# A change to a kernel

A Trainium2 kernel in raw Bass. Each change is traced through the code before it is run; then its result is given, and at the end why.

## The inputs

From the reference program:

~~~python
D_MODEL = 1024
BATCH = 1
SEQ = 256
DEPTH = 2
DEC_BATCH = 8
DEC_SEQ = 1
PAST_LEN = 2048
PAGE_SIZE = 128
N_AB = (DEPTH + 1) // 2
N_C = DEPTH // 2
D_A = D_MODEL // 2
A_GROUPS = 8
CONV_W = 3
HEAD_B = 64
D_B = D_MODEL // 2
H_B = D_B // HEAD_B
R_DECAY = 64
R_AAA = 64
R_GATE = 128
P_B = 3 * D_B + R_DECAY + R_AAA + R_GATE
P_AB = 3 * D_A + P_B
GN_EPS = 64e-5
D_C = D_MODEL
CHUNK = 128
C_GROUPS = 8
C_GROUP_CH = D_C // C_GROUPS
N_EXPERTS = 64
TOP_K = 8
N_GROUPS = 8
TOPK_GROUPS = 4
EXPERTS_PER_GROUP = N_EXPERTS // N_GROUPS
D_EXPERT = 256
D_SHARED = 256
ROUTE_SCALE = 2.5
EPS = 1e-6
kernel_name = 'hybrid_conv_rwkv7_gmlp_moe_adaln_step'
~~~

The reference program's inputs, by name, type and shape:

~~~text
x_prompt: float32 [1, 256, 1024]
x_sample: float32 [8, 1, 1024]
c_prompt: float32 [1, 1024]
c_sample: float32 [8, 1024]
state_conv: float32 [1, 8, 2, 512]
state_shift: float32 [1, 8, 1792]
state_wkv: float32 [1, 8, 8, 64, 64]
w_mod: float32 [2, 1024, 6144]
b_mod: float32 [2, 6144]
norm_g: float32 [2, 4, 1024]
ab_w_in: float32 [1, 1024, 3328]
ab_conv_w: float32 [1, 3, 512]
ab_mu: float32 [1, 1792]
ab_w0: float32 [1, 512]
ab_w_decay_up: float32 [1, 64, 512]
ab_a0: float32 [1, 512]
ab_a_up: float32 [1, 64, 512]
ab_g_up: float32 [1, 128, 512]
ab_k_k: float32 [1, 512]
ab_k_a: float32 [1, 512]
ab_r_k: float32 [1, 8, 64]
ab_gn_g: float32 [1, 512]
ab_gn_b: float32 [1, 512]
ab_w_out: float32 [1, 1024, 1024]
gm_w_in: float32 [1, 1024, 2048]
gm_b_in: float32 [1, 2048]
gm_ln_g: float32 [1, 1024]
gm_ln_b: float32 [1, 1024]
gm_w_s: float32 [1, 8, 128, 128]
gm_b_s: float32 [1, 8, 128]
gm_w_out: float32 [1, 1024, 1024]
moe_w_router: float32 [2, 1024, 64]
moe_b_router: float32 [2, 64]
moe_w_gate: float32 [2, 64, 1024, 256]
moe_w_up: float32 [2, 64, 1024, 256]
moe_w_down: float32 [2, 64, 256, 1024]
moe_ws_gate: float32 [2, 1024, 256]
moe_ws_up: float32 [2, 1024, 256]
moe_ws_down: float32 [2, 256, 1024]
~~~

## The kernel

This version passes the check below. Parts that the changes do not touch are left out, as marked.

~~~python
from contextlib import ExitStack
import numpy as np
import concourse.bass as bass
from concourse import mybir
F32 = mybir.dt.float32
ALU = mybir.AluOpType
ACT = mybir.ActivationFunctionType
AX = mybir.AxisListType
P = 128
D = 1024
DT = D // P
NPR, NSA = 256, 8
T = NPR + NSA
NSEQ = 1 + NSA
DA = DB = 512
H, HD = 8, 64
QT = DB // P
PB = 3 * DB + 256
PBT = PB // P
PROJ = 3 * DA + PB
PROJT = PROJ // P
CH = 64
NCH = NPR // CH
NE, DE = 64, 256
NG, TOPG = 8, 4
TR = T // 3
EPS, GN_EPS = 1e-6, 64e-5
ROUTE_SCALE = 2.5
BIG = 1e30
EMH = float(np.exp(-0.5))
NSMALL = 20
UNIT = 2048
MSLOTS = 5
ESLOTS = 12
ONE = 1
CAP = 64
MAXR = -(-T // CAP)
MOD_FIRST = 4
PROJ_ORDER = [12, 6, 7, 8, 9, 10, 11, 0, 1, 4, 5, 2, 3]
PROJ_TILE = [2 * u + i for u in PROJ_ORDER for i in range(2)]
MOD_PROJ = [[MOD_FIRST + u] for u in range(13)]
MOD_LATE = MOD_FIRST + sum(len(x) for x in MOD_PROJ)
NPAIR = NE // 2
EBODY = 4
NTURN = NPAIR // EBODY
PU = 6
RU = NPAIR * PU
SEL_R = NPAIR + 2
GAT_R = SEL_R // 2 * 16
XT_R = 2 * (NPAIR + 1)
CB_R = DT * (NPAIR + 1)
C_ID, C_ONE, C_BLK, C_UPS, C_UPI, C_LOS, C_LV0T, C_LV, C_S4 = 0, 128, 256, 384, 512, 640, 768, 896, 896 + 6 * 128
C_TRI = C_S4 + NSEQ
C_IOTA = C_TRI + 64
C_TOK = C_IOTA + T
C_UPT = C_TOK + 3
C_UPF = C_UPT + P
NCONST = C_UPF + P
# ... lines 59 to 84 left out
def build(nc, ins, outs):
# ... lines 86 to 91 left out
    vec_scratch = nc.dram_tensor("vec_scratch", (NSA, 6, DB), F32).ap()
    out_scratch = nc.dram_tensor("out_scratch", (NSA * H, HD), F32).ap()
    with ExitStack() as ctx:
        def sb(name, shape):
            return ctx.enter_context(nc.sbuf_tensor(name, shape, F32))
        def sem(name):
            return ctx.enter_context(nc.semaphore(name))
# ... lines 99 to 102 left out
        K = sb("K", [P, NCONST])
# ... lines 104 to 114 left out
        psum = ctx.enter_context(nc.psum_tensor("psum", [P, 8, 512], F32))
# ... lines 116 to 123 left out
            def __init__(self, base, size):
                self.base, self.at, self.size = base, 0, size
            def take(self, *shape):
                n = int(np.prod(shape))
                v = self.base[:, self.at:self.at + n]
                self.at += n
                assert self.at <= self.size, self.at
                if len(shape) == 2:
                    v = v.rearrange("p (a b) -> p a b", a=shape[0])
                if len(shape) == 3:
                    v = v.rearrange("p (a b c) -> p a b c", a=shape[0], b=shape[1])
                return v
# ... lines 136 to 150 left out
        PC = side_mem[:, 0:16].rearrange("p (c q) -> p c q", c=NCH)
# ... lines 152 to 166 left out
        XY = flat(26, 34)[:, 0:2048].rearrange("p (m h t) -> p m h t", m=2, h=H)
        X = XY[:, 0]
        Y = (XY[:, 1], flat(52, 56)[:, 0:1024].rearrange("p (h t) -> p h t", h=H))
        Z = flat(34, 38)[:, 0:1024].rearrange("p (h t) -> p h t", h=H)
# ... lines 171 to 187 left out
        ACT_NORMS, DVE_NORMS = (2, 4, 6), (0, 1, 3, 5, 7)
        def squares(k):
            return arena[:, 12 * T:20 * T].rearrange("p (c t) -> p c t", c=DT) if k == 1 else hT
# ... lines 191 to 224 left out
        S = {}
        def signals(*names):
            for n in names:
                S[n] = sem(n)
# ... lines 229 to 247 left out
        h_rows = [nc.dram_tensor(f"h_rows{l}", (T, D), F32).ap() for l in range(2)]
        nrounds = ctx.enter_context(nc.sbuf_tensor("nrounds", [P, 2], mybir.dt.int32))
        rounds = sb("rounds", [P, 2])
        slot_idx = ctx.enter_context(nc.sbuf_tensor("slot_idx", [P, 4], mybir.dt.uint32))
        so_tok = s_tmp[0:NSA].rearrange("p i j -> p (i j)")[:, 0:DB]
        def gram_bank(g):
            return g % 4 if g < 4 or 10 <= g < 14 else 4 + g % 2 if g < 10 else 4 + g % 4
# ... lines 255 to 261 left out
        def half_units(k):
            for u in (2 * k, 2 * k + 1):
                mod_unit.append(len(mix_units))
                mix_units.append(("mod", wm[u // 24, :, :, u % 24 * 256:(u % 24 + 1) * 256], DT))
# ... lines 266 to 274 left out
        U_ABO = len(mix_units)
# ... lines 276 to 278 left out
        def shared_units(l):
            mix_units.append(("shg", moe_ws_gate[l].rearrange("(p c) f -> p c f", c=DT), DT))
            mix_units.append(("shu", moe_ws_up[l].rearrange("(p c) f -> p c f", c=DT), DT))
            mix_units.append(("shd", moe_ws_down[l].rearrange("(p j) n -> p j n", j=2), 2))
# ... lines 283 to 292 left out
        U_GMI, U_GMO = N0, N0 + 8
        U_SH = (N0 - 3, N1 - 3)
        def mix_view(n):
            kind, src, a = mix_units[n]
            return ring[:, n % MSLOTS, :].rearrange("p (a n) -> p a n", a=a)
        def eslot(j):
            return (j + PU) % ESLOTS
        block = ctx.enter_context(nc.Block())
        @block.sync
        def _(sp):
            def load(dst, src, s):
                sp.dma_start(dst, src).then_inc(S[s], 16)
# ... lines 305 to 308 left out
            def wait_used(n):
                kind, l = mix_units[n][0], int(n >= N0)
                if kind == "mod":
                    sp.wait_ge(S["mod_mm"], mod_unit.index(n) + 1)
                elif kind == "proj":
                    sp.wait_ge(S["proj_mm"], 2 * (proj_unit.index(n) + 1))
                elif kind == "gmi":
                    sp.wait_ge(S["z_mm1"], 2 * (n - U_GMI + 1))
                elif kind in ("abo", "gmo"):
                    sp.wait_ge(S["out_mm"], 8 * (l + 1))
                elif kind in ("shg", "shu"):
                    sp.wait_ge(S["sh_mm"], 2 * l + (1 if kind == "shg" else 2))
                else:
                    sp.wait_ge(S["shd_mm"], 8 * (l + 1))
            def mix_load(n):
                if n >= MSLOTS:
                    wait_used(n - MSLOTS)
                sp.dma_start(mix_view(n), mix_units[n][1]).then_inc(mload[n % MSLOTS], 16)
# ... lines 327 to 341 left out
            def expert_load(l, pair2, j):
                sp.dma_start(ring[:, eslot(j), :], expert_src(l, pair2 + (j // PU * 2 + j % 2), j % PU // 2)).then_inc(eload[eslot(j)], 16)
            def experts(l, last):
# ... lines 345 to 359 left out
                if l == 0:
                    sp.wait_ge(S["unit_used"], end * RU + ONE)
            def expert_src(l, e, kind):
                w = (moe_w_gate, moe_w_up, moe_w_down)[kind]
                src = w[l, e] if isinstance(e, int) else w[l, bass.ds(e, 1)].rearrange("o a b -> (o a) b")
                return src.rearrange("(p c) n -> p (c n)", p=P)
            def free_slots(l):
                for j in range(PU):
                    expert_load(l, 0, j)
                expert_load(l, 0, PU + MSLOTS)
# ... lines 370 to 383 left out
            def load(dst, src, s):
                pool.dma_start(dst, src).then_inc(S[s], 16)
# ... lines 386 to 433 left out
            def step(i):
                n[0] += 1
                i.then_inc(S["pool_step"], 1)
                pool.wait_ge(S["pool_step"], n[0])
# ... lines 438 to 441 left out
            def row_sums(out):
                for n in (32, 16, 8, 4, 2):
                    step(nc.gpsimd.tensor_tensor(t[:, :, 0:n], t[:, :, 0:n], t[:, :, n:2 * n], ALU.add))
                step(nc.gpsimd.tensor_tensor(out, t[:, :, 0], t[:, :, 1], ALU.add))
# ... lines 446 to 473 left out
                def gather(jj, count):
                    pool.wait_ge(S["idx"], count)
                    pool.sem_inc(S["gather_go"], 1)
                    pool.indirect_dma_start(xg[jj % 2].rearrange("p c d -> p (c d)"), None, h_rows[l],
                                            bass.IndirectOffsetOnAxis(slot_idx[:, jj:jj + 1], 0)).then_inc(S["gat_" + "ab"[jj % 2]], 16)
                def first_pairs(r):
                    for j in range(2):
                        if not isinstance(r, int):
                            pool.wait_ge(S["xt_mm"], r * XT_R)
                        gather(j, r * SEL_R + (j + 1))
# ... lines 484 to 508 left out
        def _(pe):
            def mm(out, lhsT, rhs, start=True, stop=True):
                return nc.tensor.matmul(out, lhsT, rhs, start=start, stop=stop)
            def tr(out, in_):
                return nc.tensor.transpose(out, in_, ident[0:in_.shape[0], 0:in_.shape[0]])
            def arrived(n):
                pe.wait_ge(mload[n % MSLOTS], 16 * (n // MSLOTS + 1))
            def sum_squares(k):
                for c in range(DT):
                    if k in ACT_NORMS:
                        pe.wait_ge(S["sq_act"], DT * ACT_NORMS.index(k) + c + 1)
                    else:
                        pe.wait_ge(S["sq_ready"], DT * DVE_NORMS.index(k) + c + 1)
                    last = mm(psum[:, 7, 0:T], ones, squares(k)[:, c, :], c == 0, c == DT - 1)
                last.then_inc(S["ss_mm"], 1)
# ... lines 524 to 528 left out
            def mod_turn(g):
                pe.wait_ge(S["mod_row"], 2 * (g + 1))
                if g >= 1:
                    pe.wait_ge(S["mod_set"], g)
                for c in range(DT):
                    last = mm(psum[:, 7, c * NSEQ:(c + 1) * NSEQ], mrow[:, c::DT], K[:, C_S4:C_S4 + NSEQ])
                last.then_inc(S["mod_tr"], 1)
            def mod_half(k):
                if k >= 1:
                    pe.wait_ge(S["mod_row"], k)
                if k % 2 == 0 and k not in (0, MOD_FIRST):
                    mod_turn(k // 2 - 1)
                for u in (2 * k, 2 * k + 1):
# ... lines 542 to 651 left out
            def side(a, h, t):
                return a[:, h if a.shape[1] == H else h // 2, t * P:(t + 1) * P]
            def gram_products(t, m):
                for hh in range(2):
                    g = t * 10 + m * 2 + hh
                    if 6 <= g < 10:
                        pe.wait_ge(S["gram_sb"], g - 1)
                    elif g >= 18:
                        pe.wait_ge(S["gram_sb"], g - 3)
                    for h in range(4 * hh, 4 * hh + 4):
                        last = mm(psum[:, gram_bank(g), (h % 4) * P:(h % 4 + 1) * P], side(pairs[m][0], h, t), side(pairs[m][1], h, t))
                    last.then_inc(S["gram_mm"], 1)
            def level_z(t, k):
                for hh in range(2):
                    n = t * 10 + (k - 1) * 2 + hh
                    if n >= 2:
                        pe.wait_ge(S["xy"], n - 1)
                    for h in range(4 * hh, 4 * hh + 4):
                        last = mm(psum[:, 2 * hh, (h % 4) * P:(h % 4 + 1) * P], L1[:, h, :], Y[t][:, h, :])
                    last.then_inc(S["z_mm"], 1)
            def level_d(t, k):
                for hh in range(2):
                    pe.wait_ge(S["z_sb"], t * 10 + (k - 1) * 2 + hh + 1)
                    for h in range(4 * hh, 4 * hh + 4):
                        last = mm(psum[:, 2 * hh, (h % 4) * P:(h % 4 + 1) * P], X[:, h, :], Z[:, h, :])
                    for h in range(4 * hh, 4 * hh + 4):
                        if k == 5:
                            break
                        last = mm(psum[:, 2 * hh + 1, (h % 4) * P:(h % 4 + 1) * P], Z[:, h, :], X[:, h, :])
                    last.then_inc(S["d_mm"], 1)
            def chunk_rhs(c):
                t, p0, par = c // 2, 64 * (c % 2), c % 2
                if c >= 1:
                    pe.wait_ge(S["s_sb"], c)
                for h in range(H):
                    o = psum[p0:p0 + 64, 6, h * 64:(h + 1) * 64]
                    if c >= 1:
                        mm(o, Az[:, h, c * CH:(c + 1) * CH], S0T[:, h // 2, :], True, False)
                    last = mm(o, L2T[:, h, p0:p0 + 64], Vz[:, par, t, h * 64:(h + 1) * 64], c == 0, True)
                last.then_inc(S["rhs_mm"], 1)
            def chunk_u(c):
                pe.wait_ge(S["rhs_sb"], c + 1)
                p0 = 64 * (c % 2)
                for h in range(H):
                    last = mm(psum[p0:p0 + 64, 7, h * 64:(h + 1) * 64], Y[c // 2][:, h, p0:p0 + 64], rhs_s[:, h * 64:(h + 1) * 64])
                last.then_inc(S["u_mm"], 1)
# ... lines 698 to 742 left out
            chunk_rhs(1)
            level_z(1, 3)
            chunk_u(1)
            level_d(1, 3)
            chunk_out(1)
            level_z(1, 4)
            pe.wait_ge(S["s_sb"], 2)
            gram_products(1, 2)
            level_d(1, 4)
            gram_products(1, 3)
            level_z(1, 5)
            gram_products(1, 4)
            level_d(1, 5)
            pe.wait_ge(S["gram_sb"], 20)
            pe.wait_ge(S["xy"], 20)
            for c in (2, 3):
                chunk_rhs(c)
                chunk_u(c)
                chunk_out(c)
            pe.wait_ge(S["s_sb"], NCH)
            for q in range(QT):
                last = tr(psum[0:64, 0, q * P:(q + 1) * P], S0T[:, q, :])
            last.then_inc(S["wkv_tr"], 1)
            pe.wait_ge(S["samp_in"], 16)
            for q in range(QT):
                last = tr(psum[:, 1, q * NSA:(q + 1) * NSA], so_tok[:, q * P:(q + 1) * P])
            last.then_inc(S["samp_tr"], 1)
            pe.wait_ge(S["wkv_sb"], 1)
            pe.wait_ge(S["samp_sb"], 1)
            for q in range(QT):
                last = mm(psum[:, q, 0:T], blk, outT[:, q, :])
            last.then_inc(S["gn_mm"], 1)
            arrived(U_ABO)
            arrived(U_ABO + 1)
            def mixer_a_part(tiles):
                for m in tiles:
                    for q in range(QT):
                        mm(psum[:, 4 + m, 0:T], mix_view(U_ABO + q // 2)[:, q % 2, m::DT], y_a[:, q, :], q == 0, False)
            mixer_a_part((0, 1))
            pe.wait_ge(S["gn_c"], 1)
            for q in range(QT):
                last = mm(psum[:, q, 0:T], blk, tmp[:, q, :])
            last.then_inc(S["gn_mm"], 1)
            mixer_a_part((2, 3))
            def output_product(l, u0, rhs):
                for u in range(4):
                    arrived(u0 + u)
                def add(m, sources):
                    for q in sources:
                        if l == 1 and m == 0:
                            pe.wait_ge(S["sg_ready"], q + 1)
                        last = mm(psum[:, (m + 4) % 8, 0:T], mix_view(u0 + q // 2)[:, q % 2, m::DT], rhs[:, q, :], q == 0, q == 7)
                    return last
                if l == 0:
                    pe.wait_ge(S["yab_ready"], 1)
                    for m in range(4):
                        add(m, (4, 5))
                    pe.wait_ge(S["yab_ready"], 2)
                for m in range(DT):
                    add(m, (6, 7) if l == 0 and m < 4 else range(8)).then_inc(S["out_mm"], 1)
            def moe(l):
                pe.wait_ge(S["h_ready"], 2 * l + 2)
                pe.wait_ge(S["h_act"], 2 * l + 1)
                for t in range(3):
                    for c in range(DT):
                        last = mm(psum[0:TR, 0, t * NE:(t + 1) * NE], hT[:, c, t * TR:(t + 1) * TR], router[:, l, c, :], c == 0, c == DT - 1)
                last.then_inc(S["logit_mm"], 1)
                for n in range(6):
                    if n >= 2:
                        pe.wait_ge(S["htr_sb"], 6 * l + n - 1)
                    for c in range(4):
                        last = tr(psum[0:TR, 2 + n % 2, c * P:(c + 1) * P], hT[:, (n % 2) * 4 + c, (n // 2) * TR:(n // 2 + 1) * TR])
                    last.then_inc(S["htr_mm"], 1)
                u0 = U_SH[l]
                def shared_in(b, n):
                    arrived(n)
                    for j in range(2):
                        for c in range(DT):
                            last = mm(psum[:, b + j, 0:T], mix_view(n)[:, c, j::2], hT[:, c, :], c == 0, c == DT - 1)
                    last.then_inc(S["sh_mm"], 1)
                shared_in(4, u0)
                pe.wait_ge(S["mask_ready"], l + 1)
                earlier = K[0:TR, C_UPT:C_UPT + TR]
                for t in range(3):
                    for s in range(t + 1):
                        last = mm(psum[0:TR, 1, t * NE:(t + 1) * NE], earlier if s == t else ones[0:TR, 0:TR],
                                  mask[0:TR, s, :], s == 0, s == t)
                for s in range(3):
                    last = mm(psum[0:TR, 1, 3 * NE:4 * NE], ones[0:TR, 0:TR], mask[0:TR, s, :], s == 0, s == 2)
                last.then_inc(S["rank_mm"], 1)
                shared_in(6, u0 + 1)
                pe.wait_ge(S["round_set"], l + 1)
                first = pe.value_load(nrounds[0:1, 0:1], min_val=1, max_val=MAXR) if l else 0
                end = pe.value_load(nrounds[0:1, l:l + 1], min_val=1, max_val=(l + 1) * MAXR)
                def slots(r, j):
                    pe.wait_ge(S["sel"], r * SEL_R + (j + 1))
                    for t in range(3):
                        mm(psum[:, 4, 0:1], slotsel[0:TR, t].rearrange("p a s -> p (a s)"), K[0:TR, C_TOK + t:C_TOK + t + 1], t == 0, t == 2)
                    for t in range(3):
                        last = mm(psum[:, 4, 2:4], slotsel[0:TR, t].rearrange("p a s -> p (a s)"), comb[0:TR, t, 2 * j:2 * j + 2], t == 0, t == 2)
                    last.then_inc(S["slot_mm"], 1)
                pe.wait_ge(S["sh_act"], l + 1)
                slots(first, 0)
                pe.wait_ge(S["htr_sb"], 6 * l + 6)
                pe.wait_ge(S["sh_hid"], l + 1)
                arrived(u0 + 2)
                for m in range(DT):
                    if m >= 2:
                        pe.wait_ge(S["shd_sb"], 8 * l + m - 1)
                    for j in range(2):
                        last = mm(psum[:, 2 + m % 2, 0:T], mix_view(u0 + 2)[:, j, m::DT], shid[:, j, :], j == 0, j == 1)
                    last.then_inc(S["shd_mm"], 1)
                    if m == 2:
                        slots(first, 1)
                pe.wait_ge(S["shd_sb"], 8 * l + 8)
                with pe.Fori(first, end) as r:
                    pe.wait_ge(S["gat_a"], r * GAT_R + 16)
                    pe.wait_ge(S["ht_sb"], r * NPAIR + ONE)
                    for half in range(2):
                        if half:
                            pe.wait_ge(S["xt_sb"], r * XT_R + 1)
                        for c in range(4):
                            last = tr(psum[:, 5, c * P:(c + 1) * P], xg[0][:, half * 4 + c, :])
                        last.then_inc(S["xt_mm"], 1)
                    with pe.Fori(0, NTURN) as i:
                        for b in range(EBODY):
                            done1 = r * NPAIR + i * EBODY + (b + 1)
                            nb = (b + 1) % 2
                            pe.wait_ge(S["gat_" + "ab"[nb]], r * GAT_R + i * 32 + 16 * ((b + 1) // 2 + 1))
                            pe.wait_ge(S["ht_sb"], done1 - 1 + ONE)
                            pe.wait_ge(S["xt_sb"], r * XT_R + i * 8 + (2 * b + 2))
                            for c in range(4):
                                last = tr(psum[:, 5, c * P:(c + 1) * P], xg[nb][:, c, :])
                            last.then_inc(S["xt_mm"], 1)
                            s0 = eslot((b % 2) * PU)
                            def put_back(c):
                                if b or c >= 2:
                                    pe.wait_ge(S["cb_add"], r * CB_R + i * 32 + (8 * b + c) - 1 + ONE)
                                else:
                                    pe.wait_ge(S["cb_add"], r * CB_R + i * 32 + ONE)
                                mm(psum[:, 6 + c % 2, 0:T], gout[:, c::DT], selT[(b + 3) % 4]).then_inc(S["cb_mm"], 1)
                            def product(kind, bank, inp):
                                for e in range(2):
                                    pe.wait_ge(eload[s0 + 2 * kind + e], r * (RU // ESLOTS * 16) + i * 32 + 16 * (b // 2 + 1))
                                for c in range(DT):
                                    for e in range(2):
                                        x = mm(psum[64 * e:64 * e + 64, bank, 0:DE], inp[:, c, 64 * e:64 * e + 64],
                                               ring[:, s0 + 2 * kind + e, c * DE:(c + 1) * DE], c == 0, c == DT - 1)
                                        if c == DT - 1:
                                            x.then_inc(S["unit_used"], 1)
                                    if kind == 1 and c in (1, 3, 5):
                                        put_back(c // 2)
                            pe.wait_ge(S["gsil"], done1 - 1 + ONE)
                            product(0, 0, xgT[b % 2])
                            pe.wait_ge(S["sel"], r * SEL_R + i * EBODY + (b + 3))
                            for t in range(3):
                                mm(psum[:, 4, 0:1], slotsel[0:TR, t].rearrange("p a s -> p (a s)"), K[0:TR, C_TOK + t:C_TOK + t + 1], t == 0, t == 2)
                            for t in range(3):
                                last = mm(psum[:, 4, 2:4], slotsel[0:TR, t].rearrange("p a s -> p (a s)"),
                                          comb[0:TR, t, bass.ds(i * 8 + (2 * b + 4), 2)], t == 0, t == 2)
                            last.then_inc(S["slot_mm"], 1)
                            pe.wait_ge(S["xt_sb"], r * XT_R + i * 8 + (2 * b + 3))
                            for c in range(4):
                                last = tr(psum[:, 5, c * P:(c + 1) * P], xg[nb][:, 4 + c, :])
                            last.then_inc(S["xt_mm"], 1)
                            pe.wait_ge(S["ghid"], done1 - 1 + ONE)
                            pe.wait_ge(S["os_a"], done1 - 1 + ONE)
                            pe.wait_ge(S["os_b"], done1 - 1 + ONE)
                            product(1, 1, xgT[b % 2])
                            for c in (3, 4, 5):
                                put_back(c)
                            pe.wait_ge(S["ghid"], done1 + ONE)
                            pe.wait_ge(S["xt_sb"], r * XT_R + i * 8 + (2 * b + 4))
                            for j in range(2):
                                last = tr(psum[:, 5, j * P:(j + 1) * P], ghid[:, j::2])
                            last.then_inc(S["ht_mm"], 1)
                            for c in (6, 7):
                                put_back(c)
                            pe.wait_ge(S["ht_sb"], done1 + ONE)
                            for e in range(2):
                                pe.wait_ge(eload[s0 + 4 + e], r * (RU // ESLOTS * 16) + i * 32 + 16 * (b // 2 + 1))
                            for n in range(2):
                                for j in range(2):
                                    for e in range(2):
                                        x = mm(psum[64 * e:64 * e + 64, 2 + n, :], ghT[:, j, 64 * e:64 * e + 64],
                                               ring[:, s0 + 4 + e, j * D + n * 512:j * D + n * 512 + 512], j == 0, j == 1)
                                        if n == 1 and j == 1:
                                            x.then_inc(S["unit_used"], 1)
                    pe.wait_ge(S["gat_b"], (r + 1) * GAT_R)
                    pe.wait_ge(S["os_a"], (r + 1) * NPAIR + ONE)
                    pe.wait_ge(S["os_b"], (r + 1) * NPAIR + ONE)
                    for c in range(DT):
                        pe.wait_ge(S["cb_add"], r * CB_R + (DT * NPAIR + max(c - 1, 0)) + ONE)
                        mm(psum[:, 6 + c % 2, 0:T], gout[:, c::DT], selT[3]).then_inc(S["cb_mm"], 1)
                    with pe.If(r + 1 < end):
                        slots(r + 1, 0)
                        slots(r + 1, 1)
            output_product(0, U_ABO, hT)
            pe.wait_ge(S["out_sb"], 4)
            sum_squares(1)
            sum_squares(2)
            moe(0)
            sum_squares(3)
            sum_squares(4)
            pe.wait_ge(S["h_ready"], 3)
            pe.wait_ge(S["h_act"], 2)
            def beside_u(pos):
                if pos == 2:
                    pe.wait_ge(S["gmisc_in"], 32)
                    for g in range(8):
                        last = tr(psum[:, 4 + g // 4, (g % 4) * P:(g % 4 + 1) * P], wsn[:, g, :])
                    last.then_inc(S["ws_tr"], 1)
                elif pos == 8:
                    pe.wait_ge(S["z_sb1"], 8)
                    for g in range(8):
                        last = mm(psum[:, 6, 0:T], ones, z[:, 8 + g, :], g == 0, g == 7)
                    last.then_inc(S["vmu_mm"], 1)
                elif pos == 10:
                    for g in range(8):
                        pe.wait_ge(S["vc_ready"], g + 1)
                        last = mm(psum[:, 7, 0:T], ones, gt1[:, g, :], g == 0, g == 7)
                    last.then_inc(S["vvar_mm"], 1)
                elif pos == 13:
                    pe.wait_ge(S["v_ready"], 1)
                    pe.wait_ge(S["ws_sb"], 1)
                    for t in range(2):
                        for g in range(8):
                            last = tr(psum[:, 2 + 2 * t + g // 4, (g % 4) * P:(g % 4 + 1) * P], z[:, 8 + g, t * P:(t + 1) * P])
                        last.then_inc(S["vt_tr"], 1)
                    for g in range(8):
                        last = tr(psum[0:NSA, 6 + g // 4, (g % 4) * P:(g % 4 + 1) * P], z[:, 8 + g, NPR:T])
                    last.then_inc(S["vt_tr"], 1)
                elif pos == 14:
                    for t in range(2):
                        pe.wait_ge(S["vt_sb"], t + 1)
                        for g in range(8):
                            last = mm(psum[:, 2 + 2 * t + g // 4, (g % 4) * P:(g % 4 + 1) * P], vtok[:, t, g * P:(g + 1) * P], wsT[:, g, :])
                        last.then_inc(S["sg_mm"], 1)
            for pos in range(16):
                n = U_GMI + pos // 2
                if pos % 2 == 0:
                    arrived(n)
                if pos >= 2:
                    pe.wait_ge(S["z_sb1"], pos - 1)
                for c in range(DT):
                    last = mm(psum[:, pos % 2, 0:T], mix_view(n)[:, c, (pos % 2) * P:(pos % 2 + 1) * P], hT[:, c, :], c == 0, c == DT - 1)
                last.then_inc(S["z_mm1"], 1)
                beside_u(pos)
            pe.wait_ge(S["vs_sb"], 1)
            output_product(1, U_GMO, z)
            pe.wait_ge(S["out_sb"], 12)
            sum_squares(5)
            sum_squares(6)
            moe(1)
            sum_squares(7)
            for n in range(6):
                half, t = n // 3, n % 3
                pe.wait_ge(S["y_done"], 3 * DT + 4 * (half + 1))
                if n >= 2:
                    pe.wait_ge(S["fin_sb"], n - 1)
                for c in range(4):
                    last = tr(psum[0:TR, n % 2, c * P:(c + 1) * P], xT[:, half * 4 + c, t * TR:(t + 1) * TR])
                last.then_inc(S["fin_tr"], 1)
        @block.scalar
        def _(act):
            def f(out, in_, func, **kw):
                return nc.scalar.activation(out, in_, func, **kw)
            def root(k):
                act.wait_ge(S["ss_mm"], k + 1)
                f(rstd[:, :], psum[:, 7, 0:T], ACT.Sqrt, bias=eps[:, 0:1]).then_inc(S["sd_ready"], 1)
            def pre(k):
                for c in range(DT):
                    act.wait_ge(S["y_done"], DT * (k // 2 - 1) + c + 1)
                    f(hT[:, c, :], xT[:, c, :], ACT.Square, scale=D ** -0.5).then_inc(S["sq_act"], 1)
                root(k)
                sh, sc = mod[:, k // 4, 3 * (k // 2 % 2)], mod[:, k // 4, 3 * (k // 2 % 2) + 1]
                act.wait_ge(S["norm_half"], k // 2)
                for c in range(4):
                    last = f(hT[:, c, 0:NPR], hT[:, c, 0:NPR], ACT.Identity, bias=sh[:, c, 0:1], scale=sc[:, c, 0:1])
                last.then_inc(S["h_act"], 1)
            act.wait_ge(S["c_in"], 32)
            f(ctok2[0:NSEQ, :], ctok[0:NSEQ, :], ACT.Silu).then_inc(S["silu_c"], 1)
            def mod_rows(k):
                act.wait_ge(S["mod_mm"], 2 * (k + 1))
                if k >= 2:
                    act.wait_ge(S["mod_tr"], k // 2)
                f(mrow[:, k % 2 * 512:(k % 2 + 1) * 512], psum[:, 6, :], ACT.Copy).then_inc(S["mod_row"], 1)
            mod_rows(0)
            mod_rows(1)
            root(0)
            mod_rows(2)
            mod_rows(3)
            def beside_projection(pos):
                if pos == 15:
                    act.wait_ge(S["small_in"], 16 * NSMALL)
                    act.wait_ge(S["mixed"], 1)
                    f(xm[0:64, 12, :], xm[0:64, 12, :], ACT.Tanh).then_inc(S["lora_in"], 1)
                    f(xm[:, 13, :], xm[:, 13, :], ACT.Sigmoid).then_inc(S["lora_in"], 1)
                elif pos == 16:
                    act.wait_ge(S["lora_mm"], 1)
                    for q in range(QT):
                        last = f(ld[:, q, :], psum[:, 2 + q, 0:T], ACT.Sigmoid, bias=w0[:, q:q + 1])
                    last.then_inc(S["lora_sb"], 1)
                elif pos == 17:
                    act.wait_ge(S["lora_mm"], 2)
                    for q in range(QT):
                        last = f(a_sig[:, q, :], psum[:, 2 + q, 0:T], ACT.Sigmoid, bias=a0[:, q:q + 1])
                    last.then_inc(S["lora_sb"], 1)
                elif pos == 18:
                    act.wait_ge(S["lora_mm"], 3)
                    f(g_t, psum[:, 2:6, 0:T], ACT.Copy).then_inc(S["lora_sb"], 1)
                elif pos == 20:
                    act.wait_ge(S["kkss_mm"], 1)
                    f(tmp, psum[:, 2:6, 0:T], ACT.Sqrt).then_inc(S["kknorm"], 1)
                elif pos == 21:
                    act.wait_ge(S["cs_ready"], 1)
                    f(px, px, ACT.Exp).then_inc(S["exp_step"], 1)
                    f(ld, cs, ACT.Exp, scale=-1.0).then_inc(S["exp_step"], 1)
                    act.wait_ge(S["exp_step"], 2)
                    f(cs, cs, ACT.Exp).then_inc(S["exp_ready"], 1)
            for pos in range(PROJT):
                m = PROJ_TILE[pos]
                if m == 0:
                    act.wait_ge(S["st_sb"], 2)
                    act.wait_ge(S["conv_out"], 16)
                act.wait_ge(S["proj_mm"], pos + 1)
                f(conv_in[:, m, :] if m < 12 else proj[:, m, :], psum[:, pos % 2, 0:T], ACT.Copy).then_inc(S["proj_sb"], 1)
# ... lines 1070 to 1090 left out
            def outputs(l, y):
                for m in range(DT):
                    act.wait_ge(S["out_mm"], 8 * l + m + 1)
                    f(y[:, m, :], psum[:, (m + 4) % 8, 0:T], ACT.Copy).then_inc(S["out_sb"], 1)
# ... lines 1095 to 1170 left out
        def _(dve):
            V = nc.vector
            done = [0]
            def v(i):
                done[0] += 1
                i.then_inc(S["vec"], 1)
                dve.wait_ge(S["vec"], done[0])
            def over(col, n):
                return col.unsqueeze(len(col.shape)).broadcast_to([*col.shape, n])
            def inverse_root(k):
                dve.wait_ge(S["ss_mm"], k + 1)
                dve.wait_ge(S["sd_ready"], k + 1)
                v(V.reciprocal(rstd[:, :], rstd[:, :]))
            def rms(k, src, tile_ready=None):
                for c in range(DT):
                    if tile_ready:
                        dve.wait_ge(S[tile_ready[0]], tile_ready[1] + c + 1)
                    V.scalar_tensor_tensor(squares(k)[:, c, :], src[:, c, :], 1.0 / D, src[:, c, :], ALU.mult, ALU.mult).then_inc(S["sq_ready"], 1)
                inverse_root(k)
            wide = lambda n=DT: rstd[:, :].unsqueeze(1).broadcast_to([P, n, T])
            def shift_samples(l, half):
                sh, sc = mod[:, l, 3 * half], mod[:, l, 3 * half + 1]
                v(V.tensor_tensor(hT[:, :, NPR:T], hT[:, :, NPR:T], sc[:, :, 1:NSEQ], ALU.mult))
                V.tensor_tensor(hT[:, :, NPR:T], hT[:, :, NPR:T], sh[:, :, 1:NSEQ], ALU.add)
            def shift_prompt(l, half, tiles):
                sh, sc = mod[:, l, 3 * half], mod[:, l, 3 * half + 1]
                for c in tiles:
                    last = V.tensor_scalar(hT[:, c, 0:NPR], hT[:, c, 0:NPR], sc[:, c, 0:1], sh[:, c, 0:1], ALU.mult, ALU.add)
                last.then_inc(S["h_ready"], 1)
            def pre(k, l, half):
                inverse_root(k)
                V.tensor_tensor(hT[:, 0:4, :], xT[:, 0:4, :], wide(4), ALU.mult).then_inc(S["norm_half"], 1)
                v(V.tensor_tensor(hT[:, 4:8, :], xT[:, 4:8, :], wide(4), ALU.mult))
                dve.wait_ge(S["norm_half"], k // 2)
                shift_samples(l, half)
                shift_prompt(l, half, range(4, DT))
            def post(k, l, half, y, tile_ready=None):
                rms(k, y, tile_ready)
                v(V.tensor_tensor(y, y, wide(), ALU.mult))
                g = mod[:, l, 3 * half + 2]
                v(V.tensor_tensor(y[:, :, NPR:T], y[:, :, NPR:T], g[:, :, 1:NSEQ], ALU.mult))
                V.tensor_tensor(xT[:, :, NPR:T], xT[:, :, NPR:T], y[:, :, NPR:T], ALU.add)
                for c in range(DT):
                    V.scalar_tensor_tensor(xT[:, c, 0:NPR], y[:, c, 0:NPR], g[:, c, 0:1], xT[:, c, 0:NPR], ALU.mult, ALU.add).then_inc(S["y_done"], 1)
                dve.wait_ge(S["y_done"], DT * (2 * l + half + 1))
# ... lines 1216 to 1331 left out
            def wide4(col):
                return K[:, col:col + P].unsqueeze(1).broadcast_to([P, 4, P])
            quad = lambda b: psum[:, b, :].rearrange("p (h t) -> p h t", h=4)
            gram = ((L1, C_LOS), None, (L2T, C_UPS), (R1T, C_UPI), (R2T, C_UPI))
            def gram_masks(t, m):
                dst, mask_ = gram[m]
                for hh in range(2):
                    g = t * 10 + m * 2 + hh
                    dve.wait_ge(S["gram_mm"], g + 1)
                    V.tensor_tensor(dst[:, 4 * hh:4 * hh + 4, :], quad(gram_bank(g)), wide4(mask_), ALU.mult).then_inc(S["gram_sb"], 1)
# ... lines 1342 to 1355 left out
            def level_z(t, k):
                for hh in range(2):
                    hs = slice(4 * hh, 4 * hh + 4)
                    dve.wait_ge(S["z_mm"], t * 10 + (k - 1) * 2 + hh + 1)
                    V.tensor_tensor(Z[:, hs], quad(2 * hh), wide4(C_LV + k * P), ALU.mult).then_inc(S["z_sb"], 1)
            def level_xy(t, k):
                for hh in range(2):
                    hs = slice(4 * hh, 4 * hh + 4)
                    n = t * 10 + (k - 1) * 2 + hh
                    dve.wait_ge(S["d_mm"], n + 1)
                    last = V.tensor_tensor(Y[t][:, hs], Y[t][:, hs], quad(2 * hh), ALU.subtract)
                    if k < 5:
                        last = V.tensor_tensor(X[:, hs], X[:, hs], quad(2 * hh + 1), ALU.subtract)
                    last.then_inc(S["xy"], 1)
                    dve.wait_ge(S["xy"], n + 1)
            def chunk_rhs(c):
                ps = slice(64 * (c % 2), 64 * (c % 2) + 64)
                dve.wait_ge(S["rhs_mm"], c + 1)
                V.tensor_copy(rhs_s[ps, :], psum[ps, 6, :]).then_inc(S["rhs_sb"], 1)
            def chunk_u(c):
                ps = slice(64 * (c % 2), 64 * (c % 2) + 64)
                dve.wait_ge(S["u_mm"], c + 1)
                V.tensor_scalar(Uz[ps, c % 2, :], psum[ps, 7, :], -1.0, None, ALU.mult).then_inc(S["u_sb"], 1)
# ... lines 1379 to 1383 left out
                if c == 0:
                    v(V.tensor_copy(S0T, s_ps))
                else:
                    v(V.tensor_tensor(S0T, S0T, s_ps, ALU.add))
                V.tensor_tensor(S0T, S0T, over(PC[:, c, :], HD), ALU.mult).then_inc(S["s_sb"], 1)
                dve.wait_ge(S["s_sb"], c + 1)
            dve.wait_ge(S["svec_out"], 64)
            gram_masks(0, 0)
            start_inverse(0)
            mod_part(9)
            for k in range(1, 6):
                level_z(0, k)
                if k <= 3:
                    gram_masks(0, k + 1)
                level_xy(0, k)
                if k == 4:
                    mod_part(10)
            gram_masks(1, 0)
            start_inverse(1)
            mod_part(11)
            level_z(1, 1)
            chunk_rhs(0)
            level_xy(1, 1)
            chunk_u(0)
            level_z(1, 2)
            chunk_out(0)
            level_xy(1, 2)
            chunk_rhs(1)
            level_z(1, 3)
            chunk_u(1)
            level_xy(1, 3)
            chunk_out(1)
            level_z(1, 4)
            gram_masks(1, 2)
            level_xy(1, 4)
            gram_masks(1, 3)
            level_z(1, 5)
            gram_masks(1, 4)
            level_xy(1, 5)
            for c in (2, 3):
                chunk_rhs(c)
                chunk_u(c)
                if c == 2:
                    for q in range(QT):
                        last = V.scalar_tensor_tensor(bonus[:, q], bonus[:, q], gn_b[:, q:q + 1], g_t[:, q], ALU.add, ALU.mult)
                    v(last)
                    v(V.tensor_tensor(g_t, g_t, over(gn_g, T), ALU.mult))
                chunk_out(c)
            dve.wait_ge(S["samp_tr"], 1)
            V.tensor_copy(outT[:, :, NPR:T], psum[:, 1, 0:QT * NSA].rearrange("p (q s) -> p q s", q=QT)).then_inc(S["samp_sb"], 1)
            dve.wait_ge(S["samp_sb"], 1)
            dve.wait_ge(S["o_sb"], NCH)
            dve.wait_ge(S["gn_mm"], 1)
            v(V.scalar_tensor_tensor(outT, psum[:, 0:4, 0:T], -1.0 / HD, outT, ALU.mult, ALU.add))
            V.scalar_tensor_tensor(tmp, outT, 1.0 / HD, outT, ALU.mult, ALU.mult).then_inc(S["gn_c"], 1)
            v(V.tensor_tensor(outT, outT, g_t, ALU.mult))
            dve.wait_ge(S["gn_mm"], 2)
            dve.wait_ge(S["gn_sd"], 1)
            for q in (slice(0, 2), slice(2, 4)):
                v(V.reciprocal(tmp[:, q], tmp[:, q]))
                v(V.tensor_tensor(outT[:, q], outT[:, q], tmp[:, q], ALU.mult))
                V.tensor_tensor(outT[:, q], outT[:, q], bonus[:, q], ALU.add).then_inc(S["yab_ready"], 1)
            def moe(l):
                if l == 0:
                    dve.wait_ge(S["rwkv_free"], 1)
                g3 = lambda a: a[0:TR]
                dve.wait_ge(S["score_ready"], l + 1)
                v(V.tensor_tensor(g3(sel), g3(score), brout[:, l].unsqueeze(1).broadcast_to([TR, 3, NE]), ALU.add))
                for t in range(3):
                    for g in range(NG):
                        last = V.max(out=gt8[0:TR, t, g, :], in_=sel[0:TR, t, g * 8:(g + 1) * 8])
                v(last)
                v(V.tensor_tensor(g3(grp), gt8[0:TR, :, :, 0], gt8[0:TR, :, :, 1], ALU.add))
                for t in range(3):
                    a = grp[0:TR, t].unsqueeze(1).broadcast_to([TR, NG, NG])
                    b = grp[0:TR, t].unsqueeze(2).broadcast_to([TR, NG, NG])
                    c1, c2 = (c[0:TR, t].rearrange("p (g h) -> p g h", g=NG) for c in (cmp1, cmp2))
                    V.tensor_tensor(c1, a, b, ALU.is_gt)
                    v(V.tensor_tensor(c2, a, b, ALU.is_equal))
                v(V.tensor_tensor(g3(cmp2), g3(cmp2), K[0:TR, C_TRI:C_TRI + 64].unsqueeze(1).broadcast_to([TR, 3, 64]), ALU.mult))
                v(V.tensor_tensor(g3(cmp1), g3(cmp1), g3(cmp2), ALU.add))
                v(V.tensor_reduce(g3(rank), g3(cmp1).rearrange("p t (g h) -> p t g h", g=NG), AX.X, ALU.add))
                v(V.tensor_scalar(g3(gm), g3(rank), float(TOPG), None, ALU.is_lt))
                eg = lambda a: a[0:TR].rearrange("p t (g e) -> p t g e", g=NG)
                v(V.tensor_tensor(eg(selm), eg(sel), over(g3(gm), 8), ALU.mult))
                v(V.tensor_scalar(g3(gm), g3(gm), -1.0, BIG, ALU.add, ALU.mult))
                v(V.tensor_tensor(eg(selm), eg(selm), over(g3(gm), 8), ALU.add))
                for t in range(3):
                    v(V.max(out=top8[0:TR, t, :], in_=selm[0:TR, t, :]))
                    v(V.match_replace(out=rep[0:TR, t, :], in_to_replace=top8[0:TR, t, :], in_values=selm[0:TR, t, :], imm_value=-2 * BIG))
                V.tensor_tensor(g3(mask), g3(rep), g3(selm), ALU.is_lt).then_inc(S["mask_ready"], 1)
                dve.wait_ge(S["mask_ready"], l + 1)
                v(V.tensor_tensor(g3(score), g3(score), g3(mask), ALU.mult))
                v(V.tensor_reduce(csum[0:TR], g3(score), AX.X, ALU.add))
                v(V.reciprocal(csum[0:TR], csum[0:TR]))
                v(V.tensor_scalar(csum[0:TR], csum[0:TR], ROUTE_SCALE, None, ALU.mult))
                V.memset(comb[0:TR, :, NE:NE + 4], 0.0)
                V.memset(posm[0:TR, :, NE:NE + 4], -1.0)
                v(V.tensor_tensor(comb[0:TR, :, 0:NE], g3(score), over(csum[0:TR], NE), ALU.mult))
                dve.wait_ge(S["rank_mm"], l + 1)
                pm = posm[0:TR, :, 0:NE]
                v(V.scalar_tensor_tensor(pm, psum[0:TR, 1, 0:3 * NE].rearrange("p (t e) -> p t e", t=3), 1.0, g3(mask), ALU.add, ALU.mult))
                v(V.tensor_scalar(pm, pm, -1.0, None, ALU.add))
                v(V.tensor_reduce(cmax[0:TR], psum[0:TR, 1, 3 * NE:4 * NE], AX.X, ALU.max))
                for n in range(1, MAXR):
                    v(V.tensor_scalar(cthr[0:TR, n - 1:n], cmax[0:TR], float(CAP * n), None, ALU.is_gt))
                v(V.tensor_reduce(cmax[0:TR], cthr[0:TR, 0:MAXR - 1], AX.X, ALU.add))
                v(V.tensor_scalar(rounds[0:TR, l:l + 1], cmax[0:TR], 1.0, None, ALU.add))
                if l:
                    v(V.tensor_tensor(rounds[0:TR, 1:2], rounds[0:TR, 0:1], rounds[0:TR, 1:2], ALU.add))
                V.memset(gout, 0.0)
                V.memset(selT[3], 0.0)
                V.tensor_copy(nrounds[0:TR, l:l + 1], rounds[0:TR, l:l + 1]).then_inc(S["round_set"], 1)
                dve.wait_ge(S["round_set"], l + 1)
                first = dve.value_load(nrounds[0:1, 0:1], min_val=1, max_val=MAXR) if l else 0
                end = dve.value_load(nrounds[0:1, l:l + 1], min_val=1, max_val=(l + 1) * MAXR)
                def choose(j2):
                    iota = K[0:TR, C_IOTA:C_IOTA + CAP].unsqueeze(1).broadcast_to([TR, 2, CAP])
                    for t in range(3):
                        p = posm[0:TR, t, bass.ds(j2, 2)] if not isinstance(j2, int) else posm[0:TR, t, j2:j2 + 2]
                        last = V.tensor_tensor(slotsel[0:TR, t], iota, over(p, CAP), ALU.is_equal)
                    last.then_inc(S["sel"], 1)
                def take_slots(jj, count):
                    dve.wait_ge(S["slot_mm"], count)
                    V.tensor_copy(idxf[:, jj:jj + 1], psum[:, 4, 0:1])
                    V.tensor_copy(wt[0:64, jj:jj + 1], psum[0:64, 4, 2:3])
                    V.tensor_copy(wt[64:128, jj:jj + 1], psum[64:128, 4, 3:4]).then_inc(S["idxf"], 1)
                    dve.wait_ge(S["idxf"], count)
                    V.tensor_copy(slot_idx[:, jj:jj + 1], idxf[:, jj:jj + 1])
                    V.tensor_scalar(selT[jj], K[:, C_IOTA:C_IOTA + T], idxf[:, jj:jj + 1], None, ALU.is_equal).then_inc(S["idx"], 1)
                def add_back(base, tiles=range(DT)):
                    for c in tiles:
                        dve.wait_ge(S["cb_mm"], base + (c + 1))
                        V.tensor_tensor(yacc[:, c, :], yacc[:, c, :], psum[:, 6 + c % 2, 0:T], ALU.add).then_inc(S["cb_add"], 1)
                choose(0)
                dve.wait_ge(S["sh_act"], l + 1)
                dve.wait_ge(S["sh_mm"], 2 * l + 2)
                V.tensor_tensor(shid, ssil, psum[:, 6:8, 0:T], ALU.mult).then_inc(S["sh_hid"], 1)
                take_slots(0, first * SEL_R + 1)
                choose(2)
                take_slots(1, first * SEL_R + 2)
                dve.wait_ge(S["shd_sb"], 8 * l + 8)
                with dve.Fori(first, end) as r:
                    with dve.Fori(0, NTURN) as i:
                        for b in range(EBODY):
                            done1 = r * NPAIR + i * EBODY + (b + 1)
                            used0 = r * RU + i * (EBODY * PU) + b * PU
                            choose(i * 8 + (2 * b + 4))
                            take_slots((b + 2) % 4, r * SEL_R + i * EBODY + (b + 3))
                            dve.wait_ge(S["cb_add"], r * CB_R + i * 32 + 8 * b + ONE)
                            add_back(r * CB_R + i * 32 + 8 * b, range(3))
                            dve.wait_ge(S["gsil"], done1 + ONE)
                            dve.wait_ge(S["unit_used"], used0 + 4 + ONE)
                            dve.wait_ge(S["ht_mm"], done1 - 1 + ONE)
                            V.scalar_tensor_tensor(ghid, gsil, wt[:, b:b + 1], psum[:, 1, 0:DE], ALU.mult, ALU.mult).then_inc(S["ghid"], 1)
                            add_back(r * CB_R + i * 32 + 8 * b, range(3, DT))
                            dve.wait_ge(S["unit_used"], used0 + 6 + ONE)
                            V.tensor_copy(gout[:, 512:D], psum[:, 3, :]).then_inc(S["os_b"], 1)
                    dve.wait_ge(S["cb_add"], r * CB_R + DT * NPAIR + ONE)
                    add_back(r * CB_R + DT * NPAIR)
                    dve.wait_ge(S["cb_add"], r * CB_R + CB_R + ONE)
                    V.memset(selT[3], 0.0)
                    V.tensor_scalar(posm[0:TR, :, :], posm[0:TR, :, :], -float(CAP), None, ALU.add).then_inc(S["next"], 1)
                    with dve.If(r + 1 < end):
                        dve.wait_ge(S["next"], r + 1)
                        for j in range(2):
                            choose(2 * j)
                            take_slots(j, (r + 1) * SEL_R + (j + 1))
            post(1, 0, 0, yacc, ("out_sb", 0))
            pre(2, 0, 1)
            moe(0)
            post(3, 0, 1, yacc)
            pre(4, 1, 0)
            vz, uz = z[:, 8:16, :], z[:, 0:8, :]
            dve.wait_ge(S["ws_tr"], 1)
            V.tensor_tensor(wsT.rearrange("p (a g) n -> p a g n", a=2), psum[:, 4:6, :].rearrange("p a (g n) -> p a g n", g=4),
                            upi_full.unsqueeze(1).unsqueeze(1).broadcast_to([P, 2, 4, P]), ALU.mult).then_inc(S["ws_sb"], 1)
            dve.wait_ge(S["z_sb1"], 8)
            dve.wait_ge(S["vmu_mm"], 1)
            v(V.tensor_scalar(mu_b, psum[:, 6, 0:T], 1.0 / D, None, ALU.mult))
            v(V.tensor_tensor(vz, vz, mu_b.unsqueeze(1).broadcast_to([P, 8, T]), ALU.subtract))
            for g in range(DT):
                V.scalar_tensor_tensor(gt1[:, g], vz[:, g], 1.0 / D, vz[:, g], ALU.mult, ALU.mult).then_inc(S["vc_ready"], 1)
            dve.wait_ge(S["vvar_mm"], 1)
            dve.wait_ge(S["ln_sd"], 1)
            v(V.reciprocal(rstd[:, :], rstd[:, :]))
            v(V.tensor_tensor(vz, vz, wide(), ALU.mult))
            for g in range(8):
                last = V.tensor_scalar(vz[:, g], vz[:, g], ln_g[:, g:g + 1], ln_b[:, g:g + 1], ALU.mult, ALU.add)
            last.then_inc(S["v_ready"], 1)
            dve.wait_ge(S["v_ready"], 1)
            dve.wait_ge(S["gmisc_in"], 32)
            for g in range(8):
                last = V.tensor_scalar(gt2[:, g, NPR:T], vz[:, g, NPR:T], ws00[:, g:g + 1], bsb[:, g, 0:1], ALU.mult, ALU.add)
            v(last)
            for t in range(2):
                dve.wait_ge(S["sg_mm"], t + 1)
                for a in range(2):
                    v(V.tensor_tensor(gt2[:, 4 * a:4 * a + 4, t * P:(t + 1) * P],
                                      psum[:, 2 + 2 * t + a, :].rearrange("p (g n) -> p g n", g=4), bsb[:, 4 * a:4 * a + 4, :], ALU.add))
            for g in range(DT):
                dve.wait_ge(S["z_sb1"], 8 + g + 1)
                V.tensor_tensor(uz[:, g], uz[:, g], gt2[:, g], ALU.mult).then_inc(S["sg_ready"], 1)
            post(5, 1, 0, gt1, ("out_sb", 8))
            pre(6, 1, 1)
            moe(1)
            post(7, 1, 1, yacc)
_INS = ['x_prompt', 'x_sample', 'c_prompt', 'c_sample', 'state_conv', 'state_shift', 'state_wkv', 'w_mod', 'b_mod', 'norm_g',
        'ab_w_in', 'ab_conv_w', 'ab_mu', 'ab_w0', 'ab_w_decay_up', 'ab_a0', 'ab_a_up', 'ab_g_up', 'ab_k_k', 'ab_k_a', 'ab_r_k',
        'ab_gn_g', 'ab_gn_b', 'ab_w_out', 'gm_w_in', 'gm_b_in', 'gm_ln_g', 'gm_ln_b', 'gm_w_s', 'gm_b_s', 'gm_w_out',
        'moe_w_router', 'moe_b_router', 'moe_w_gate', 'moe_w_up', 'moe_w_down', 'moe_ws_gate', 'moe_ws_up', 'moe_ws_down']
_OUTS = [(1, NPR, D), (NSA, 1, D), (1, 1, 2, DA), (1, NSA, 2, DA), (1, 1, PB), (1, NSA, PB), (1, 1, H, HD, HD), (1, NSA, H, HD, HD), (1, NSA, 1, D)]
def kernel(**inputs):
    import concourse.bacc as _bacc
    from concourse.bass_utils import run_bass_kernel_spmd as _run
    nc = _bacc.Bacc("TRN2", target_bir_lowering=False, num_devices=1)
    arrays, ins, outs = {}, [], []
    for name in _INS:
        a = np.ascontiguousarray(inputs[name])
        arrays[f"in_{name}"] = a
        ins.append(nc.dram_tensor(f"in_{name}", a.shape, F32, kind="ExternalInput").ap())
    arrays["shape_constants"] = shape_constants()
    ins.append(nc.dram_tensor("shape_constants", (P, NCONST), F32, kind="ExternalInput").ap())
    for i, shape in enumerate(_OUTS):
        outs.append(nc.dram_tensor(f"out_{i}_dram", shape, F32, kind="ExternalOutput").ap())
    build(nc, ins, outs)
    r = _run(nc, [arrays], core_ids=[0])
    return tuple(r.results[0][f"out_{i}_dram"] for i in range(len(_OUTS)))
~~~

## The check

Each version is built for the chip and then run in the instruction-level simulator with its race detector on. The run must end, and the outputs must be finite and agree with the reference within bounds. A version can fail by a data race, a semaphore race, a deadlock, NaN or inf, wrong values, a read of memory that it has not written, or a refusal by the build. The simulator fills memory that was never written with NaN and refuses most reads of bytes that still belong to an earlier tile.

## Change 1, to the kernel above

~~~diff
--- before.py
+++ after.py
@@ -890,8 +890,6 @@
                                                ring[:, s0 + 2 * kind + e, c * DE:(c + 1) * DE], c == 0, c == DT - 1)
                                         if c == DT - 1:
                                             x.then_inc(S["unit_used"], 1)
-                                    if kind == 1 and c in (1, 3, 5):
-                                        put_back(c // 2)
                             pe.wait_ge(S["gsil"], done1 - 1 + ONE)
                             product(0, 0, xgT[b % 2])
                             pe.wait_ge(S["sel"], r * SEL_R + i * EBODY + (b + 3))
@@ -909,14 +907,12 @@
                             pe.wait_ge(S["os_a"], done1 - 1 + ONE)
                             pe.wait_ge(S["os_b"], done1 - 1 + ONE)
                             product(1, 1, xgT[b % 2])
-                            for c in (3, 4, 5):
-                                put_back(c)
                             pe.wait_ge(S["ghid"], done1 + ONE)
                             pe.wait_ge(S["xt_sb"], r * XT_R + i * 8 + (2 * b + 4))
                             for j in range(2):
                                 last = tr(psum[:, 5, j * P:(j + 1) * P], ghid[:, j::2])
                             last.then_inc(S["ht_mm"], 1)
-                            for c in (6, 7):
+                            for c in range(DT):
                                 put_back(c)
                             pe.wait_ge(S["ht_sb"], done1 + ONE)
                             for e in range(2):
@@ -1531,12 +1527,11 @@
                             choose(i * 8 + (2 * b + 4))
                             take_slots((b + 2) % 4, r * SEL_R + i * EBODY + (b + 3))
                             dve.wait_ge(S["cb_add"], r * CB_R + i * 32 + 8 * b + ONE)
-                            add_back(r * CB_R + i * 32 + 8 * b, range(3))
                             dve.wait_ge(S["gsil"], done1 + ONE)
                             dve.wait_ge(S["unit_used"], used0 + 4 + ONE)
                             dve.wait_ge(S["ht_mm"], done1 - 1 + ONE)
                             V.scalar_tensor_tensor(ghid, gsil, wt[:, b:b + 1], psum[:, 1, 0:DE], ALU.mult, ALU.mult).then_inc(S["ghid"], 1)
-                            add_back(r * CB_R + i * 32 + 8 * b, range(3, DT))
+                            add_back(r * CB_R + i * 32 + 8 * b)
                             dve.wait_ge(S["unit_used"], used0 + 6 + ONE)
                             V.tensor_copy(gout[:, 512:D], psum[:, 3, :]).then_inc(S["os_b"], 1)
                     dve.wait_ge(S["cb_add"], r * CB_R + DT * NPAIR + ONE)
~~~

### Trace

1. The hunks.
   - PE hunk 1: drops `put_back(0..2)` from inside `product(1, ...)`. It touches banks 6/7, `gout`, `selT`, `cb_mm` and `cb_add`.
   - PE hunk 2: drops `put_back(3..5)` before the `ghid` wait. All eight now follow `ht_mm`, ahead of the `ht_sb` wait.
   - DVE hunk: drops `add_back(..., range(3))` before the gate. One full `add_back` over eight tiles follows the `ghid` write. It touches `yacc`, banks 6/7 and `cb_add`.

2. Count of increments. Before, PE issued 3+3+2 = 8 `cb_mm` per pair and DVE 3+5 = 8 `cb_add`. Now each issues 8 in one run, c = 0..7. With NPAIR = 32 a round gives 256, plus 8 in the tail, which is `CB_R` = 8*33 = 264. Tile order is unchanged, so cumulative values keep their meaning.

3. Can PE and DVE wait on each other? Pair r=0, i=0, b=0.
   - PE runs `product(0)` (`unit_used` +2) and `product(1)` (+2), then waits `ghid >= done1 + ONE` = 2.
   - DVE needs `unit_used >= used0 + 4 + ONE` = 5, `gsil >= 2` and `ht_mm >= done1 - 1 + ONE` = 1. None of these printed conditions needs a put-back of this pair. It writes `ghid`; PE transposes, raises `ht_mm`, and starts `put_back(0)`.
   - `put_back(0)` and `(1)` wait `cb_add >= ONE`, already met. `put_back(2)` waits `2-1+ONE` = 2, given by DVE's add of tile 0, which waits only `cb_mm >= 1`. `put_back(7)` waits 7, the add of tile 5.
   - DVE's `unit_used >= used0 + 6 + ONE` comes after all adds, and PE reaches the down products without needing it. The chain moves.

4. Middle pair b=2, i=3, r=0. The base is 96+16 = 112. DVE passes `cb_add >= 112 + ONE` from pair 1's adds. `put_back(0)` waits 111+ONE, `put_back(1)` 112+ONE, `put_back(2)` 113+ONE. For b=3 the base is 120, and its last add gives 128+ONE, which the next turn's `i * 32 + ONE` expects.

5. Bank 6/7 reuse. Does a put-back write a bank that DVE still reads? `put_back(c)` requires adds through c-2, the last reader of that bank. At b >= 1, c=0 requires the previous pair's add 6 (bank 6), and c=1 requires add 7 (bank 7). At b=0 both require all previous adds. Add c waits `base + (c + 1)` on `cb_mm`, attached to the matmul itself. While DVE reads one bank, PE writes the other, so no collision arises here.

6. `gout` lifetime. Put-backs read the previous pair's output, after the PE waits for `os_a` and `os_b` at `done1 - 1 + ONE`. DVE overwrites `gout[:, 512:D]` after `unit_used >= used0 + 6 + ONE`, raised by down matmuls issued after all eight put-backs. The Trainium skill's TensorE page states that matmuls start and complete in program order. DVE has also waited for all eight `cb_mm`. The ACT half is in the left-out `moe` code, so its wait is not visible.

7. `selT` lifetime. Pair b reads `selT[(b + 3) % 4]`, and pair b+1's `take_slots` rewrites that slot. The later put-backs might seem exposed: for b=0 slot 3 is read, and b=1 writes slot 3. DVE reaches that write only after the full `add_back` of b=0, whose last wait is `cb_mm >= base + 8`. This closes it. The end memset of `selT[3]` follows the tail's adds.

8. `yacc` dependence on DVE. Each tile is read and written once per pair. `dve.wait_ge(S["cb_add"], ... 8 * b + ONE)` still precedes the pair's adds and covers the previous pair's writes. Tiles inside one pair are disjoint.

9. `ghid` and the gate operands. The STT reads `wt[:, b:b+1]`, written two `take_slots` earlier and covered by the `idxf` waits. It reads bank 1 after four `unit_used` increments, and overwrites `ghid` only after the previous `ht_mm`. None of these orders depended on the removed adds. The next `product(1)` into bank 1 waits `ghid >= done1 - 1 + ONE`.

10. Bank 5, and the last pair. After the `ghid` transposes only banks 6/7 are written, until the `ht_sb` wait. The next bank-5 transposes also wait `ht_sb`. The tail asks `cb_add` at 256+ONE for c=0, matching 32 pairs. A second round starts from `CB_R` = 264, after the tail's eight adds. Operands and shapes are the same calls, so legality and space do not move.

11. Weighing. No printed wait lost its producer, and each relocated access keeps its guard. ACT's hidden MoE waits remain unseen; cumulative `cb_mm` and `cb_add` totals at pair end match. The riskiest access is the late `selT`/`gout` read, closed by the last `cb_mm` wait in `add_back`. The forecast is a pass, with less overlap.

Verdict before the run: it passes the check (chance of passing: 93 in 100).

### Result

The version passed the check. It also gave the right result on a Trainium2 chip.

## Why change 1 passed

A near version deadlocked:

~~~text
DeadlockException: Deadlock detected!
simulate(): machine quiescent with 6 timeline(s) still parked — deadlock:
  Core 0: DVE waits for PE, PE waits for DVE.
  The program has branches, so an instruction said to be still to come may never run.
  Core 0: DVE is stuck at I-6345 (TensorTensor, kernel.py:1513): cb_mm (Sem232) is 0 and must be >= 1. PE I-3143 (Matmult, kernel.py:511) would add 1, but comes 4 instructions after I-3132, where PE is stuck; 79 more instructions would add to it.
[cut]
~~~

From that version to this one:

~~~diff
--- before.py
+++ after.py
@@ -1528,10 +1528,9 @@
                             take_slots((b + 2) % 4, r * SEL_R + i * EBODY + (b + 3))
                             dve.wait_ge(S["cb_add"], r * CB_R + i * 32 + 8 * b + ONE)
-                            add_back(r * CB_R + i * 32 + 8 * b, range(3))
                             dve.wait_ge(S["gsil"], done1 + ONE)
                             dve.wait_ge(S["unit_used"], used0 + 4 + ONE)
                             dve.wait_ge(S["ht_mm"], done1 - 1 + ONE)
                             V.scalar_tensor_tensor(ghid, gsil, wt[:, b:b + 1], psum[:, 1, 0:DE], ALU.mult, ALU.mult).then_inc(S["ghid"], 1)
-                            add_back(r * CB_R + i * 32 + 8 * b, range(3, DT))
+                            add_back(r * CB_R + i * 32 + 8 * b)
                             dve.wait_ge(S["unit_used"], used0 + 6 + ONE)
                             V.tensor_copy(gout[:, 512:D], psum[:, 3, :]).then_inc(S["os_b"], 1)
~~~

The easiest break was a cycle between PE and DVE. PE now issues all eight `put_back(c)` after `pe.wait_ge(S["ghid"], done1 + ONE)`, so DVE must write `ghid` before it waits for any `cb_mm` of that pair. It does: the `scalar_tensor_tensor` with `.then_inc(S["ghid"], 1)` now stands before the single `add_back`. Its waits on `gsil`, `unit_used` (four product increments) and the previous `ht_mm` need no put-back of the pair.

The near version kept `add_back(..., range(3))` ahead of that write. DVE is stuck at a TensorTensor with `cb_mm` 0, needing 1. PE is stuck at I-3132, before I-3143, which would raise it. The message cuts off PE's wait; it is likely the one on `ghid`, which DVE had not yet written. The 80 possible increments match 4*8 + 8 printed put-backs in each of two MoE layers.

The other risks close too. `put_back` waits `cb_add` through tile c-2 before reusing a bank. The full `add_back` waits for all eight `cb_mm` before DVE rewrites `gout[:, 512:D]` or the next pair's `selT`. These orders come from the code's semaphores, and the cycle rule follows from its waits.

The trace in hindsight. The forecast was right. Step 3 decided it: it walked from `unit_used` to `ghid`, `ht_mm`, the put-backs and then the adds, which is the order the near version broke. The recount agrees: `put_back(2)` waits 2 and `put_back(7)` waits 7 at r=0, i=0, b=0; i=3, b=2 has base 112; `CB_R` is 264. Step 6 left the ACT half of `gout` open because its lines are left out. The simulator pass settles that for the simulated runs, and the chip run gave the right result. The trace never tried the near ordering, so it did not name how thin the margin is.

To carry over. When one engine's producers are moved behind a wait on another engine, check that the other engine signals that wait before its first wait on the moved producers; then recheck bank and buffer reuse with the unchanged cumulative counts.
